# A change to a kernel

A Trainium2 kernel in Tile. Each change is traced through the code before it is run; then its result is given, and at the end why.

## The inputs

From the reference program:

~~~python
D_MODEL = 1024
BATCH = 1
SEQ = 256
DEPTH = 2
EPS = 1e-6
HEAD_DIM = 64
ATTN_Q_HEADS = 8
ATTN_KV_HEADS = 2
ATTN_GROUP = ATTN_Q_HEADS // ATTN_KV_HEADS
ATTN_WIDTH = ATTN_Q_HEADS * HEAD_DIM
KV_WIDTH = ATTN_KV_HEADS * HEAD_DIM
WINDOW = 128
ATTN_BLOCK = WINDOW
ROPE_THETA = 10000.0
SSM_HEADS = 8
SSM_HEAD_DIM = 64
SSM_WIDTH = SSM_HEADS * SSM_HEAD_DIM
SSM_GROUPS = 2
SSM_HEADS_PER_GROUP = SSM_HEADS // SSM_GROUPS
SSM_STATE = 128
CONV_WIDTH = 4
CONV_CH = SSM_WIDTH + 2 * SSM_GROUPS * SSM_STATE
CHUNK = 128
MIX_WIDTH = ATTN_WIDTH + SSM_WIDTH
IN_WIDTH = ATTN_WIDTH + 2 * KV_WIDTH + SSM_WIDTH + CONV_CH + SSM_HEADS
IN_SPLITS = [ATTN_WIDTH,
             ATTN_WIDTH + KV_WIDTH,
             ATTN_WIDTH + 2 * KV_WIDTH,
             ATTN_WIDTH + 2 * KV_WIDTH + SSM_WIDTH,
             ATTN_WIDTH + 2 * KV_WIDTH + SSM_WIDTH + CONV_CH]
FFN_DIM = 2816
N_EXPERTS = 8
TOP_K = 2
EXPERT_DIM = 3584
MOE_BLOCK = 256
N_DENSE = (DEPTH + 1) // 2
~~~

The reference program's inputs, by name, type and shape:

~~~text
x: float32 [1, 256, 1024]
c: float32 [1, 1024]
positions: int32 [1, 256]
ada_w: float32 [2, 1024, 6144]
ada_b: float32 [2, 6144]
norm_mix_g: float32 [2, 1024]
norm_ffn_g: float32 [2, 1024]
w_in: float32 [2, 1024, 2312]
w_out: float32 [2, 1024, 1024]
attn_sinks: float32 [2, 8]
conv_w: float32 [2, 4, 1024]
conv_b: float32 [2, 1024]
dt_bias: float32 [2, 8]
a_log: float32 [2, 8]
d_skip: float32 [2, 8]
ssm_norm_g: float32 [2, 512]
ffn_w_gate: float32 [1, 1024, 2816]
ffn_w_up: float32 [1, 1024, 2816]
ffn_w_down: float32 [1, 2816, 1024]
router_w: float32 [1, 1024, 8]
moe_w_gate: float32 [1, 8, 1024, 3584]
moe_w_up: float32 [1, 8, 1024, 3584]
moe_w_down: float32 [1, 8, 3584, 1024]
final_norm_g: float32 [1024]
~~~

## The kernel

This version passes the check below. Parts that the changes do not touch are left out, as marked.

~~~python
import numpy as np
from contextlib import ExitStack
import concourse.bass as bass
import concourse.tile as tile
from concourse import mybir
F32 = mybir.dt.float32
F32R = mybir.dt.float32r
I32 = mybir.dt.int32
U32 = mybir.dt.uint32
AF = mybir.ActivationFunctionType
OP = mybir.AluOpType
AX = mybir.AxisListType
P = 128
D = 1024
KT = D // P
T = 256
DEPTH = 2
EPS = 1e-6
IN_W = 2312
FFN = 2816
NE = 8
ED = 3584
CAP = P
NEG = -1.0e30
RAW = 2080
RAW_BUFS = 8
SPLIT_BUFS = 5
LOOK = 2
DT_Y = 2
DEC_Y = 1
# ... lines 31 to 37 stand in the diff
TWO_PI = [6.28125, 0.0019340515136718750, 1.25590001e-06, 1.15e-12]
def two_pi_parts():
    left = 2.0 * np.pi
    parts = []
    for bits in (9, 11, 11):
        e = np.floor(np.log2(left))
        q = 2.0 ** (e - bits + 1)
        v = np.floor(left / q) * q
        parts.append(float(v))
        left -= v
    parts.append(float(np.float32(left)))
    return parts
class Weight:
    def __init__(self, parts, nk, width):
        self.parts, self.half, self.width = parts, nk // 2, width
    def _at(self, which, k):
        t = self.parts[k // self.half][which]
        o = (k % self.half) * self.width
        return t[:, o:o + self.width]
    def hi(self, k, a=0, b=None):
        return self._at(0, k)[:, a:b]
    def lo(self, k, a=0, b=None):
        return self._at(1, k)[:, a:b]
class Stream:
    def __init__(self, nc, raw_pool, split_pool, units):
        self.nc, self.raw_pool, self.split_pool, self.units = nc, raw_pool, split_pool, units
        self.loaded = 0
        self.held = 0
        self.spare = []
        self.borrowed = {}
        self.tiles = {}
        self.parts = {}
        self.next = 0
# ... lines 71 to 75 left out
    def pump(self):
        while self.loaded < len(self.units):
            j = self.loaded
            if self.held < RAW_BUFS:
                self.held += 1
                self.load(j, [self.raw_pool.tile([P, RAW], F32, name="raw")])
            else:
# ... lines 83 to 87 left out
                self.load(j, spare[0][1]())
            self.loaded += 1
    def load(self, j, parts):
        base = 0
        loads = self.units[j]["loads"]
        if callable(loads):
            loads = loads()
        for t in parts:
            w = t.shape[-1]
            for a, b, src in loads:
                lo, hi = max(a, base), min(b, base + w)
                if lo >= hi:
                    continue
                dst = t[:, lo - base:hi - base]
                f = src.shape[-1]
                if len(src.shape) == 3 and hi - lo < f:
                    src = src[:, (lo - a) // f, (lo - a) % f:(lo - a) % f + hi - lo]
                elif len(src.shape) == 3:
                    src = src[:, (lo - a) // f:(hi - a) // f]
                    dst = dst.rearrange("p (k f) -> p k f", f=f)
                else:
                    src = src[:, lo - a:hi - a]
                self.nc.sync.dma_start(dst, src)
            base += w
        self.tiles[j] = parts
    def lend(self, limit, parts):
        self.spare.append((limit, parts))
        self.pump()
# ... lines 116 to 123 left out
    def _split(self):
        if self.split_unit is None:
            j = self.split_to
            while j < len(self.units) and self.units[j]["kind"] != "w":
# ... lines 128 to 135 left out
        hi = self.split_pool.tile([P, RAW // 2], F32R, name="hi")
# ... lines 137 to 148 left out
    def near(self):
        j = self.split_to if self.split_unit is None else self.split_unit
        while j < len(self.units) and self.units[j]["kind"] != "w":
            j += 1
        return not any(u["kind"] == "m" for u in self.units[self.next + 2:j])
    def prime(self, n=LOOK):
        while self.split_count < self.used_count + n and self.near() and self._split():
            pass
    def take(self, tag, nk):
# ... lines 158 to 161 left out
        while j not in self.parts or len(self.parts[j]) < 2:
# ... lines 163 to 192 left out
def trunk(ctx, tc, x, c, positions, ada_w, ada_b, norm_mix_g, norm_ffn_g, w_in, w_out, attn_sinks,
# ... lines 194 to 196 left out
    V, A, G, PE = nc.vector, nc.scalar, nc.gpsimd, nc.tensor
    const = ctx.enter_context(tc.tile_pool(name="const", bufs=1))
    raw_pool = ctx.enter_context(tc.tile_pool(name="raws", bufs=RAW_BUFS))
    split_pool = ctx.enter_context(tc.tile_pool(name="splits", bufs=SPLIT_BUFS))
    act = ctx.enter_context(tc.tile_pool(name="act", bufs=1))
    psum = ctx.enter_context(tc.tile_pool(name="psum", bufs=1, space=bass.MemoryType.PSUM))
    def ps(tag):
        return psum.tile([P, 512], F32, name="ps_" + tag, tag=tag, bufs={"w": 3, "m": 3, "d": 1, "a": 1}[tag])
    def bcast_rows(src, n, off=0):
        return bass.AP(tensor=src.tensor, offset=src.offset + off, ap=[[0, P], [1, n]])
# ... lines 207 to 209 left out
    def add_cols(tag, w2d, c0, width):
        for kh in range(2):
            src = w2d[kh * 512:(kh + 1) * 512, c0:c0 + width].rearrange("(k p) f -> p k f", p=P)
            add_w(tag, [(0, 4 * width, src)], 4 * width)
    def add_rows(tag, w2d, r0, nrow):
        src = w2d[r0:r0 + nrow * P, :].rearrange("(k p) f -> p k f", p=P)
        add_w(tag, [(0, nrow * D, src)], nrow * D)
# ... lines 217 to 222 left out
    def win_units(l):
        out_ = []
        for tag, c0, width in WIN:
            if width == 256:
                src = w_in[l, :, c0:c0 + width].rearrange("(k p) f -> p k f", p=P)
                out_.append(lambda s=src, t=tag: add_w((t, l), [(0, 8 * 256, s)], 8 * 256))
            else:
                for kh in range(2):
                    src = w_in[l, kh * 512:(kh + 1) * 512, c0:c0 + width].rearrange("(k p) f -> p k f", p=P)
                    out_.append(lambda s=src, t=tag, w=width: add_w((t, l), [(0, 4 * w, s)], 4 * w))
        return out_
    def ffn_units():
        out_ = []
        def add_d(r0):
            src = ffn_w_down[0, r0:r0 + 256, :].rearrange("(k p) f -> p k f", p=P)
            out_.append(lambda s=src: add_w(("d", "ffn"), [(0, 2048, s)], 2048))
        for c0 in range(0, FFN, 256):
            for wt, tag in ((ffn_w_gate[0], "g"), (ffn_w_up[0], "u")):
                src = wt[:, c0:c0 + 256].rearrange("(k p) f -> p k f", p=P)
                out_.append(lambda s=src, t=tag: add_w((t, "ffn"), [(0, 2048, s)], 2048))
            if c0:
                add_d(c0 - 256)
        add_d(FFN - 256)
        return out_
    def add_ada_half(l, part, k2):
        src = ada_w[l, k2 * 2 * P:(k2 + 1) * 2 * P, 4096 + part * D:4096 + (part + 1) * D].rearrange("(k p) f -> p k f", p=P)
# ... lines 249 to 253 left out
    def add_first(half, k2):
        rows = ada_w[0, k2 * 2 * P:(k2 + 1) * 2 * P, :]
        units.append(dict(kind="raw", tag=("first", half, k2), n=2048, loads=[
            (i * D, (i + 1) * D, rows[:, i * D + half * 512:i * D + half * 512 + 512].rearrange("(k p) f -> p k f", p=P))
# ... lines 258 to 263 left out
    for i, j in enumerate(FIRST):
# ... lines 265 to 267 left out
        for _ in range(FILL[i]):
# ... lines 269 to 276 left out
    n_late = 3 * KT + 4
    ada_at = [n_late * min(i + 1, LATE_FFN) // LATE_FFN - n_late * min(i, LATE_FFN) // LATE_FFN for i in range(n_ffn)]
    n = 0
    for i, f in enumerate(ffn_units()):
        f()
        for _ in range(ada_at[i]):
            if n < 4:
                add_ada_half(0, 1, n)
            else:
                add_ada(1, (n - 4) // KT, (n - 4) % KT)
            n += 1
    for f in win_units(1):
        f()
    wo_units(1)
    kinds = "HLHLHLHL"
    expert_at = {0: 0}
    half = P // 2
    chunks = [(c0, min(1024, ED - c0)) for c0 in range(0, ED, 1024)]
    LAST = len(chunks) - 1
    def add_m(tag, w4d, p, r0, rows, c0, width):
        def loads():
            e = expert_at[p]
            if isinstance(e, int):
                src = w4d[0, e, r0:r0 + rows, c0:c0 + width].rearrange("(k p) f -> p k f", p=P)
            else:
                src = w4d[0, bass.ds(e, 1), r0:r0 + rows, c0:c0 + width].rearrange("e (k p) f -> p (e k) f", p=P)
            return [(0, 2048, src)]
        units.append(dict(kind="w" if kinds[p] == "H" else "m", tag=(tag, p), loads=loads, n=2048))
    def add_down(p, ch):
        c0, width = chunks[ch]
        for r0 in range(c0, c0 + width, 2 * P):
            add_m("d", moe_w_down, p, r0, 2 * P, 0, D)
    even = [(q, ch) for ch in range(LAST + 1) for q in range(2)]
    ahead_by_one = [(0, 0), (0, 1), (1, 0), (0, 2), (1, 1), (0, 3), (1, 2), (1, 3)]
    items = [(p + q, ch) for p, order in ((0, ahead_by_one), (2, even), (4, even), (6, ahead_by_one)) for q, ch in order]
# ... lines 312 to 320 stand in the diff
            for r0 in range(0, D, rows):
                add_m(tag, wt, p, r0, rows, c0, width)
        if pend_d is not None:
            add_down(*pend_d)
        pend_d = (p, ch)
    add_down(*pend_d)
    S = Stream(nc, raw_pool, split_pool, units)
    jp = const.tile([P, P], F32)
    G.iota(jp, pattern=[[1, P]], base=0, channel_multiplier=-1, allow_small_or_imprecise_dtypes=True)
    iota_t = const.tile([P, T], F32)
    G.iota(iota_t, pattern=[[1, T]], base=1, channel_multiplier=0, allow_small_or_imprecise_dtypes=True)
    ident = const.tile([P, P], F32)
    V.tensor_scalar(ident, jp, 0.0, None, op0=OP.is_equal)
    rank_at = const.tile([P, NE], F32)
    G.iota(rank_at, pattern=[[1, NE // 2], [NE // 2, 2]], base=0, channel_multiplier=0, allow_small_or_imprecise_dtypes=True)
    pick8 = const.tile([P, NE], F32)
    V.tensor_reduce(pick8, ident.rearrange("p (i c) -> p c i", i=4)[:, 0:NE, :], axis=AX.X, op=OP.add)
    tri = const.tile([P, P], F32)
    V.tensor_scalar(tri, jp, 0.0, None, op0=OP.is_ge)
    BF = mybir.dt.bfloat16
    before = const.tile([P, P], BF)
    V.tensor_scalar(before, jp, 0.0, None, op0=OP.is_gt)
    masks = act.tile([P, 2, 2 * T], BF, name="masks", tag="masks")
    amask2 = masks[:, 0].rearrange("p (a t) -> p a t", a=2)
    amask4 = masks[:, 1].rearrange("p (a t) -> p a t", a=4)
    dmask4 = const.tile([P, 4, P], BF)
    identb = const.tile([P, P], BF)
    for i in range(2):
        V.tensor_scalar(amask2[:, i, 0:P], jp, 0.0, NEG, op0=OP.is_le, op1=OP.mult)
        V.tensor_scalar(amask2[:, i, P:T], jp, 0.0, NEG, op0=OP.is_gt, op1=OP.mult)
    for i in range(4):
        V.tensor_scalar(amask4[:, i, :], jp, 0.0, NEG, op0=OP.is_gt, op1=OP.mult)
        V.tensor_scalar(dmask4[:, i, :], jp, 0.0, NEG, op0=OP.is_lt, op1=OP.mult)
# ... lines 354 to 360 left out
    iota8 = const.tile([P, NE], F32)
    G.iota(iota8, pattern=[[1, NE]], base=0, channel_multiplier=0, allow_small_or_imprecise_dtypes=True)
    tok1 = const.tile([P, 2], F32)
    G.iota(tok1, pattern=[[P, 2]], base=1, channel_multiplier=1, allow_small_or_imprecise_dtypes=True)
    crow = act.tile([P, D], F32, name="crow", tag="misc")[0:8, 0:P]
    nc.scalar.dma_start(crow, bass.AP(tensor=c.tensor, offset=c.offset, ap=[[P, 8], [1, P]]))
    xtok = act.tile([P, 2, D], F32, name="xtok", tag="A8")
# ... lines 368 to 371 left out
    nc.scalar.dma_start(rows2[0:96, :], bass.AP(tensor=ada_b.tensor, offset=ada_b.offset, ap=[[P, 96], [1, P]]))
    nc.scalar.dma_start(rows2[96:112, :], bass.AP(tensor=norm_mix_g.tensor, offset=norm_mix_g.offset, ap=[[P, 16], [1, P]]))
    S.pump()
    ct = const.tile([P, KT], F32)
# ... lines 376 to 378 left out
    cth = act.tile([P, KT], F32, name="cth", tag="amp", bufs=2)
    A.activation(cth, ct, AF.Tanh)
    V.scalar_tensor_tensor(ct, cth, 1.0, ct, op0=OP.add, op1=OP.mult)
    total = act.tile([P, 2], F32, name="total", tag="ftot")
    for b in range(2):
        junk = act.tile([P, D], F32, name="junk", tag="adar")
        started = A.activation(junk, xtok[:, b, :], AF.Square, accum_out=total[:, b:b + 1])
    with tc.issue_after(started.ins):
        o = 0
        col = {"nmg": 112}
        for nm, t, n in (("nfg", norm_ffn_g, 16), ("ng", ssm_norm_g, 8), ("cb", conv_b, 16), ("cw", conv_w, 64)):
            src = bass.AP(tensor=t.tensor, offset=t.offset, ap=[[P, n], [1, P]])
# ... lines 391 to 398 left out
        nc.scalar.dma_start(pos_i, bass.AP(tensor=positions.tensor, offset=positions.offset, ap=[[1, P], [P, 2]]))
        ifr = const.tile([P, 32], F32)
        nc.scalar.dma_start(ifr, bcast_rows(inv_freq, 32))
        rw = const.tile([P, KT, NE], F32)
        nc.scalar.dma_start(rw, router_w[0].rearrange("(k p) e -> p k e", p=P))
    xT = const.tile([P, KT, T], F32)
# ... lines 405 to 423 left out
        V.tensor_scalar(half, half, 0.5, None, op0=OP.mult)
# ... lines 425 to 456 left out
    def first_step(half, k2):
# ... lines 458 to 461 left out
        for k in range(2):
            for i in range(2):
                q = k * 2 + i
                PE.matmul(p[32 * q:32 * q + 32, :], ct[:, k2 * 2 + k:k2 * 2 + k + 1].to_broadcast([P, 32]),
                          t[:, i * D + k * 512:i * D + (k + 1) * 512], start=(k2 == 0), stop=(k2 == 3))
        S.release(j)
        if k2 == 3:
            ada_ps[1] = act.tile([P, D], F32, name="adar", tag="adar")[:, 0:512]
# ... lines 470 to 481 left out
    def ada_late(l, g, k):
        j, t = S.take_raw(("ada", l, g, k))
        if k == 0:
            ada_acc[g] = act.tile([P, 2048], F32, name="adacc", tag=("A8", "B8", "xbc")[g])
# ... lines 486 to 489 left out
        if k == KT - 1:
# ... lines 491 to 494 left out
    def half_late(l, part, k2):
        j, t = S.take_raw(("adah", l, part, k2))
        if k2 == 0:
            ada_acc[3] = act.tile([P, D], F32, name="adacc", tag="cx")
        acc = ada_acc[3]
        for k in range(2):
            kk = k2 * 2 + k
            tk = t[:, k * D:(k + 1) * D]
# ... lines 503 to 508 left out
        if k2 == 3:
# ... lines 510 to 512 left out
            r = act.tile([P, D], F32, name="adar", tag="adar")
# ... lines 514 to 521 left out
    def ada_out(l, g, p):
        r = act.tile([P, D], F32, name="adar", tag="adar")[:, 0:512]
# ... lines 524 to 530 left out
    def ada_half(l, part, k2):
# ... lines 532 to 535 left out
        for k in range(2):
            kk = k2 * 2 + k
            for i in range(2):
                q = k * 2 + i
                PE.matmul(p[32 * q:32 * q + 32, :], ct[:, kk:kk + 1].to_broadcast([P, 32]),
                          t[:, k * D + i * 512:k * D + (i + 1) * 512], start=(k2 == 0), stop=(k2 == 3))
        S.release(j)
        if k2 == 3:
            r = act.tile([P, D], F32, name="adar", tag="adar")[:, 0:512]
# ... lines 545 to 555 left out
    def rsqrt(ss, scale, n, tag):
# ... lines 557 to 566 left out
        for _ in range(3):
# ... lines 568 to 572 left out
    class Norm:
# ... lines 574 to 582 left out
        def rstd(self):
            if self.total is not None:
                return rsqrt(self.total, 1.0 / D, 2, "n")
# ... lines 586 to 590 left out
            return rsqrt(p2[:, 0:2], 1.0 / D, 2, "n")
# ... lines 592 to 597 left out
    def make_amp(l, which, ks=slice(0, KT)):
        amp = act.tile([P, KT], F32, name="amp", tag="amp", bufs=2)
# ... lines 600 to 602 left out
    def modulate(norm, l, which, amp):
        h = (act.tile([P, KT, T], F32R, name="act_hi", tag="act_hi"), act.tile([P, KT, T], F32R, name="act_lo", tag="act_lo"))
        modulate_part(norm.rstd_bc(), l, which, amp, h, range(KT))
        return h
    def modulate_part(r, l, which, amp, h, ks):
        hi, lo = h
# ... lines 609 to 616 left out
        PE.matmul(o_, s_hi, m_hi, start=start, stop=False, skip_group_check=True)
        PE.matmul(o_, s_hi, m_lo, start=False, stop=False, skip_group_check=True)
        PE.matmul(o_, s_lo, m_hi, start=False, stop=stop, skip_group_check=True)
# ... lines 620 to 622 left out
    def tick(n=1):
        for _ in range(n):
# ... lines 625 to 633 left out
    def drain():
        while chains:
# ... lines 636 to 641 left out
    def feat_half(l, h, tag, banks, kh, mid=None, late=None):
        hi, lo = h
        w = S.take((tag, l), 4)
        for hf in range(2):
            ks = (2 * hf, 2 * hf + 1)
            if len(banks) == 3:
                for k in ks:
                    kk_ = kh * 4 + k
                    mm3(banks[2][0:8, 0:T], w.hi(k, 512, 520), w.lo(k, 512, 520), hi[:, kk_, :], lo[:, kk_, :],
                        kk_ == 0, kk_ == KT - 1)
            for i in range(4):
                b = banks[i // 2][:, (i % 2) * T:(i % 2 + 1) * T]
                for k in ks:
                    kk_ = kh * 4 + k
                    mm3(b, w.hi(k, i * P, (i + 1) * P), w.lo(k, i * P, (i + 1) * P), hi[:, kk_, :], lo[:, kk_, :],
                        kk_ == 0 and i % 2 == 0, kk_ == KT - 1)
# ... lines 658 to 671 left out
    def tok_tile(l, h, tag, width):
        hi, lo = h
        bs = [ps("w"), ps("w")]
        nk = 2048 // width
        for kh in range(KT // nk):
            w = S.take((tag, l), nk)
            for hf in range(2):
                for b in range(2):
                    for k in range(hf * nk // 2, (hf + 1) * nk // 2):
                        kk_ = kh * nk + k
                        mm3(bs[b][:, 0:width], hi[:, kk_, b * P:(b + 1) * P], lo[:, kk_, b * P:(b + 1) * P],
                            w.hi(k), w.lo(k), kk_ == 0, kk_ == KT - 1)
# ... lines 684 to 693 left out
    def mixer(l, h, second=None, third=None):
        xbc = act.tile([P, 8, T], F32, name="xbc", tag="xbc")
# ... lines 696 to 701 left out
        cx = act.tile([P, 2, 512], F32, name="cx", tag="cx")
        qr = act.tile([P, 2, 512], F32, name="qr", tag="qr")
        vtok = misc[:, 0].rearrange("p (b t) -> p b t", b=2)
        kr = act.tile([P, 2, P], F32, name="kr", tag="kr")
        qT = xbc[:, 0:4, :]
# ... lines 707 to 714 left out
        cbm = cx[:, 0].rearrange("p (i t) -> p i t", i=4)
# ... lines 716 to 768 left out
        def attn_unit(n, g, hf, bk):
# ... lines 770 to 784 left out
            for j in range(nh):
                A.activation(smv[:, j, :], bkv[:, j, :], AF.Exp, bias=mx[:, j:j + 1], scale=0.125, accum_out=rs[:, j:j + 1])
# ... lines 787 to 799 left out
            pt = act.tile([P, nb, nh, P], F32, name="pt", tag="pt", bufs=2)
            A.activation(pt.rearrange("p a b t -> p (a b t)"), p_, AF.Copy)
            yield 1
            av = ps("m")
            for j in range(nh):
                o_ = av[64 * (j % 2):64 * (j % 2) + 64, (j // 2) * P:(j // 2 + 1) * P]
                for kb in range(nb):
                    PE.matmul(o_, vtok[:, kb, g * 64:(g + 1) * 64], pt[:, kb, j, :], start=(kb == 0), stop=(kb == nb - 1))
# ... lines 808 to 812 left out
        def q_chain(bsq):
            qrs = {}
            for b in (1, 0):
                qrs[b] = qr[:, b]
# ... lines 817 to 839 left out
        def conv(b0, b1, base):
            for i in range(4):
# ... lines 842 to 845 left out
                acc = xbc[:, ci, :]
# ... lines 847 to 850 left out
            for i in range(base, base + 4, 2):
                th = act.tile([P, 512], F32, name="th", tag="rm", bufs=2)
                xv = xbc[:, i:i + 2, :].rearrange("p i t -> p (i t)")
# ... lines 854 to 858 left out
        def wait_for(*keys):
            while not all(k in ready for k in keys):
                yield 1
        def dt_chain(bx):
            v_, e_, u_, s_, q_, _ = (dv[:, i, :] for i in range(6))
# ... lines 864 to 899 left out
        def bc_chain(b0, b1):
# ... lines 901 to 903 left out
            for ch in range(2):
                for g in range(2):
                    i = ch * 2 + g
                    PE.matmul(cb_ps[:, i * P:(i + 1) * P], xbc[:, 4 + g, ch * P:(ch + 1) * P],
                              xbc[:, 6 + g, ch * P:(ch + 1) * P], start=True, stop=True)
# ... lines 909 to 912 left out
            for g in range(2):
                PE.transpose(bt_ps[:, g * P:(g + 1) * P], xbc[:, 4 + g, 0:P], ident)
# ... lines 915 to 917 left out
        def decay(ch, g):
# ... lines 919 to 925 left out
            mt = act.tile([P, 4, P], F32, name="mt", tag="mt" if ch == 0 else "sm", bufs=2 if ch == 0 else 4)
            mts[ch, g] = mt
            for h4 in range(4):
                hh = ch * 8 + g * 4 + h4
                A.activation(mt[:, h4, :], bc[:, h4 * P:(h4 + 1) * P], AF.Exp, bias=nacs[:, hh:hh + 1])
# ... lines 931 to 936 left out
            G.tensor_tensor(mt, mt, cbm[:, ch * 2 + g, :][:, None, :].to_broadcast([P, 4, P]), op=OP.mult)
            ready.add(("decay", ch, g))
        def x_chain(b0, b1):
# ... lines 940 to 942 left out
            xdd = cx[:, 1]
            for b in range(2):
                p = ps("m")
                for i in range(4):
                    PE.transpose(p[:, i * P:(i + 1) * P], xbc[:, i, b * P:(b + 1) * P], ident)
# ... lines 948 to 961 left out
            for ch in range(2):
# ... lines 963 to 968 left out
                if ch == 1:
                    yoff = ps("m")
                    for g in range(2):
                        PE.matmul(yoff[:, g * 256:(g + 1) * 256], xbc[:, 6 + g, P:T], hp[:, g * 256:(g + 1) * 256],
# ... lines 973 to 980 left out
        def ssm_out(g):
# ... lines 982 to 985 left out
            for ch in range(2):
                A.activation(misc[:, 3], yg[:, ch, :], AF.Square, accum_out=gs[:, g, ch:ch + 1])
# ... lines 988 to 1016 left out
            feat_half(l, h, "bc", bcb, 1)
            spawn(dt_chain(bcb[2]))
            spawn(bc_chain(*bcb[:2]))
            angles()
            feat_half(l, h, "x", xb, 1)
            spawn(x_chain(*xb))
        else:
            S.prime()
            b0, b1, bx = feat_tile(l, h, "bc")
            spawn(dt_chain(bx))
            spawn(bc_chain(b0, b1))
            spawn(x_chain(*feat_tile(l, h, "x")))
        spawn(q_chain(tok_tile(l, h, "q", 512)))
        spawn(k_chain(tok_tile(l, h, "kv", 256)))
        for g in range(2):
            spawn(ssm_out(g))
            spawn(mix_chain(g))
        for g in range(2):
            bz = tok_tile(l, h, f"z{g}", 256)
            for b in range(2):
                zv = zs[:, b, g * 256:(g + 1) * 256]
                A.activation(zv, bz[b][:, 0:256], AF.Tanh, scale=0.5)
                V.scalar_tensor_tensor(zv, zv, 1.0, bz[b][:, 0:256], op0=OP.add, op1=OP.mult)
            ready.add(("z", g))
        mhi = act.tile([P, KT, T], F32R, name="mx_hi", tag="act_hi")
        mlo = act.tile([P, KT, T], F32R, name="mx_lo", tag="act_lo")
        mixed.extend((mhi, mlo))
        ready.add("win")
        return mhi, mlo, ready
    def out_proj(l, m, norm, route=None):
        mhi, mlo, ready = m
        banks = [ps("w"), ps("w"), ps("w"), ps("d")]
        for n, kp in enumerate(WO_ORDER):
            while (("mix", kp) if kp < 2 else ("ssm", kp - 2)) not in ready:
# ... lines 1051 to 1062 stand in the diff
                last = n == 3 and k == 1
                for m_ in range(8):
                    b = banks[m_ // 2][:, (m_ % 2) * T:(m_ % 2 + 1) * T]
                    mm3(b, w.hi(k, m_ * P, (m_ + 1) * P), w.lo(k, m_ * P, (m_ + 1) * P), mhi[:, kk_, :], mlo[:, kk_, :],
                        n == 0 and k == 0 and m_ % 2 == 0, last)
                    if last:
                        V.scalar_tensor_tensor(xT[:, m_, :], b, mod(l, 2)[:, m_:m_ + 1], xT[:, m_, :], op0=OP.mult, op1=OP.add)
                        norm.add(m_)
                        if route:
                            route.add(m_)
                    if m_ == 3:
                        tick()
                S.used()
                tick()
        assert not chains
    def ffn(h, fill):
        hi, lo = h
        fill = list(fill)
        dn = [ps("w"), ps("w"), ps("w"), ps("d")]
        nh = FFN // 256
        count = [0]
        def filler():
            count[0] += 1
            for _ in range(ada_at[count[0] - 1]):
                fill.pop(0)()
        def proj(tag, i):
            b = ps("m")
            w = S.take((tag, "ffn"), 8)
            for hf in range(2):
                for m_ in range(2):
                    for k in range(4 * hf, 4 * hf + 4):
                        mm3(b[:, m_ * T:(m_ + 1) * T], w.hi(k, m_ * P, (m_ + 1) * P), w.lo(k, m_ * P, (m_ + 1) * P),
                            hi[:, k, :], lo[:, k, :], k == 0 and m_ == 0, k == KT - 1)
                S.used()
            filler()
            return b
        def down(i, hh, hl):
            w = S.take(("d", "ffn"), 2)
            for k in range(2):
                for m_ in range(8):
                    mm3(dn[m_ // 2][:, (m_ % 2) * T:(m_ % 2 + 1) * T], w.hi(k, m_ * P, (m_ + 1) * P),
                        w.lo(k, m_ * P, (m_ + 1) * P), hh[:, k, :], hl[:, k, :],
                        i == 0 and k == 0 and m_ % 2 == 0, i == nh - 1 and k == 1)
                S.used()
            filler()
        prev = None
        for i in range(nh):
            g = proj("g", i)
            u = proj("u", i)
            sg = act.tile([P, 512], F32, name="sg", tag="rm", bufs=2)
            A.activation(sg, g, AF.Silu)
            V.tensor_tensor(sg, sg, u, op=OP.mult)
            hh = act.tile([P, 2, T], F32R, name="hh", tag="mt", bufs=2)
            hl = act.tile([P, 2, T], F32R, name="hl", tag="pt", bufs=2)
            sgv = sg.rearrange("p (a b) -> p a b", a=2)
            A.activation(hh, sgv, AF.Copy)
            V.tensor_tensor(hl, sgv, hh.bitcast(F32), op=OP.subtract)
            if prev:
                down(*prev)
            prev = (i, hh, hl)
        down(*prev)
# ... lines 1124 to 1154 stand in the diff
            for src in (htok_h, htok_l):
# ... lines 1156 to 1173 stand in the diff
            V.tensor_tensor(sg, sg, gu[1], op=OP.mult)
# ... lines 1175 to 1188 stand in the diff
        V.tensor_scalar(oht, iota_t, info[:, 0:1], None, op0=OP.is_equal)
        for m_ in range(KT):
            p_ = ps("m")
            PE.matmul(p_[:, 0:T], ys[m_ // 4][:, m_ % 4 * P:(m_ % 4 + 1) * P], oht, start=True, stop=True)
            V.scalar_tensor_tensor(xT[:, m_, :], p_[:, 0:T], mod(1, 5)[:, m_:m_ + 1], xT[:, m_, :], op0=OP.mult, op1=OP.add)
    class Route:
        def __init__(self, amp, norm):
            self.amp, self.norm = amp, norm
        def prepare(self):
            amp, sh = self.amp, mod(1, 3)
            self.diag = [act.tile([P, 4, P], F32, name="diag", tag="mt", bufs=2) for _ in range(2)]
            self.shb = [act.tile([P, 512], F32, name="shb", tag="pt", bufs=2) for _ in range(2)]
            for hf in range(2):
                V.tensor_tensor(self.diag[hf], ident[:, None, :].to_broadcast([P, 4, P]),
                                amp[:, hf * 4:hf * 4 + 4, None].to_broadcast([P, 4, P]), op=OP.mult)
            shw = act.tile([P, 8, KT, NE], F32, name="shw", tag="hp")
            self.rwa = shw[:, 0:4].rearrange("p a k e -> p (a k e)").rearrange("p (k r e) -> p k r e", k=KT, r=4)
            V.tensor_tensor(self.rwa, rw[:, :, None, :].to_broadcast([P, KT, 4, NE]), amp[:, :, None, None].to_broadcast([P, KT, 4, NE]),
                            op=OP.mult)
            self.lb = act.tile([P, NE], F32, name="lb", tag="lb")
            self.mv = act.tile([P, 2, NE, 2], F32, name="mv", tag="mv")
            V.tensor_copy(self.mv[:, :, :, 0], tok1[:, :, None].to_broadcast([P, 2, NE]))
            V.tensor_tensor(shw[:, 4], rw, sh[:, :, None].to_broadcast([P, KT, NE]), op=OP.mult)
            V.tensor_reduce(shw[:, 5, 0], shw[:, 4].rearrange("p k e -> p e k"), axis=AX.X, op=OP.add)
            lb_ps = ps("a")
            with tc.issue_after(mark[1]):
                PE.matmul(lb_ps[:, 0:NE], ones, shw[:, 5, 0], start=True, stop=True)
            with tc.issue_after(mark[0]):
                V.tensor_copy(self.lb, lb_ps[:, 0:NE])
            for hf in range(2):
                p_ = ps("m")
                for k in range(4):
                    kk_ = hf * 4 + k
# ... lines 1222 to 1237 left out
    def moe(route):
# ... lines 1239 to 1251 left out
        gfull = act.tile([P, 2, NE], F32, name="gfull", tag="gfull")
        msk = act.tile([P, 2, NE], BF, name="msk", tag="msk")
        slot = act.tile([P, 2, NE], F32, name="slot", tag="slot")
# ... lines 1255 to 1260 left out
        V.tensor_tensor(oh8, iota8[:, None, None, :].to_broadcast([P, 2, 2, NE]), ix[:, :, 0:2, None].to_broadcast([P, 2, 2, NE]),
                        op=OP.is_equal)
# ... lines 1263 to 1267 left out
        V.scalar_tensor_tensor(slot, pp[:, 0:16].rearrange("p (b e) -> p b e", b=2), 1.0, msk, op0=OP.add, op1=OP.mult)
        htok_h = act.tile([P, 2, D], F32R, name="htok_h", tag="A8")
        htok_l = act.tile([P, 2, D], F32R, name="htok_l", tag="B8")
        def token_rows(hf):
            for hf_, b, p_ in route.xp:
# ... lines 1273 to 1275 left out
                t = act.tile([P, 512], F32, name="ht", tag="rm", bufs=2)
                V.scalar_tensor_tensor(t, p_, r[:, b:b + 1], route.shb[hf], op0=OP.mult, op1=OP.add)
                A.activation(htok_h[:, b, sl], t, AF.Copy)
                (G if (hf, b) != (0, 1) else V).tensor_tensor(htok_l[:, b, sl], t, htok_h[:, b, sl].bitcast(F32), op=OP.subtract)
        def onehot(ps_):
            oh = act.tile([P, 2, 2, P], F32R, name="oh", tag="hp")
            for q, p in enumerate(ps_):
                for b in range(2):
                    col = slot[:, b, 0:1] if p == 0 else pick[:, 0, b, p:p + 1]
                    if kinds[p] == "H":
                        i_ = V.tensor_scalar(oh[:, b, q, :], iota_t[:, 0:P], col, None, op0=OP.is_equal)
                    else:
                        i_ = V.tensor_scalar(oh[:, b, q, :].rearrange("p (c s) -> p c s", c=2),
                                             iota_t[:, None, 0:half].to_broadcast([P, 2, half]), col, None, op0=OP.is_equal)
                    oh_ins[0] = i_.ins
            return oh
# ... lines 1292 to 1304 left out
        V.tensor_tensor(gfull, og8[:, :, 0, :], og8[:, :, 1, :], op=OP.add)
# ... lines 1306 to 1310 left out
        at, gt, both = wide[:, 0], wide[:, 1], wide[:, 2:4]
        keys = act.tile([P, NE, NE], F32, name="keys", tag="sq", bufs=3)
        key, rank, who, cap, over = [keys[:, i] for i in range(5)]
        V.scalar_tensor_tensor(key, iota8, -1.0 / 16, cp[:, 0:8], op0=OP.mult, op1=OP.add)
        V.memset(key[:, 0:1], 4.0 * T)
        V.tensor_tensor(gt, key[:, None, :].to_broadcast([P, NE, NE]), key[:, :, None].to_broadcast([P, NE, NE]), op=OP.is_gt)
        V.tensor_reduce(rank, gt, axis=AX.X, op=OP.add)
        V.tensor_tensor(at, rank[:, None, :].to_broadcast([P, NE, NE]), rank_at[:, :, None].to_broadcast([P, NE, NE]), op=OP.is_equal)
        V.tensor_tensor(gt, at, iota8[:, None, :].to_broadcast([P, NE, NE]), op=OP.mult)
        V.tensor_reduce(who, gt, axis=AX.X, op=OP.add)
        who_i = act.tile([P, NE], I32, name="who_i", tag="who_i")
        V.tensor_copy(who_i, who)
        for p in range(1, NE):
            expert_at[p] = nc.values_load(who_i[0:1, p:p + 1], engines=[mybir.EngineType.SP], min_val=0, max_val=NE - 1)
        pick = act.tile([P, 2, 2, NE], F32, name="pick", tag="dv")
        for i, src in enumerate((slot, gfull)):
# ... lines 1327 to 1330 left out
        V.tensor_scalar(cap, cap, float(half), None, op0=OP.add)
        V.scalar_tensor_tensor(over, cp[:, 0:8], 0.0, cap, op0=OP.add, op1=OP.subtract)
        late_slot = act.tile([P, 2, NE], F32, name="late_slot", tag="eac")
        V.tensor_tensor(late_slot, slot, cap[:, None, :].to_broadcast([P, 2, NE]), op=OP.subtract)
        V.tensor_scalar(late_slot, late_slot, 0.0, None, op0=OP.max)
        cmax = act.tile([P, 1], F32, name="cmax", tag="cmax")
        V.tensor_reduce(cmax, over, axis=AX.X, op=OP.max)
        V.tensor_scalar(cmax, cmax, 0.0, None, op0=OP.max)
        cnt_i = act.tile([P, 1], I32, name="cnt_i", tag="cnt_i")
        V.tensor_copy(cnt_i, cmax)
        inf = act.tile([P, NE, 2], F32, name="inf", tag="inf")
        after_onehot.close()
        def info(ps_, oh):
            n = len(ps_)
            p_ = ps("m")
            for q, p in enumerate(ps_):
                for b in range(2):
                    PE.matmul(p_[:, q * 2:q * 2 + 2], oh[:, b, q, :].bitcast(F32), mv[:, b, p, :], start=(b == 0), stop=(b == 1))
            V.tensor_copy(inf[:, ps_[0]:ps_[0] + n, :], p_[:, 0:2 * n].rearrange("p (q c) -> p q c", q=n))
        xh = act.tile([P, 2, KT, P], F32R, name="xh", tag="act_hi")
        xl = act.tile([P, KT, half], F32, name="xl", tag="masks")
        def gather_part(ps_, oh, k2):
            n = len(ps_)
            banks = []
            for src in (htok_h, htok_l):
                p_ = ps("m")
                banks.append(p_[:, 0:2 * n * P].rearrange("p (k q s) -> p k q s", k=2, q=n))
                for k in range(2):
                    f = k2 * 2 + k
                    for b in range(2):
                        PE.matmul(p_[:, k * n * P:(k + 1) * n * P], src[:, b, f * P:(f + 1) * P],
                                  oh[:, b, 0:n].rearrange("p q s -> p (q s)"), start=(b == 0), stop=(b == 1))
# ... lines 1363 to 1370 left out
        def gather(ps_, oh):
            return [lambda k2=k2: gather_part(ps_, oh, k2) for k2 in range(4)] + [lambda: info(ps_, oh)]
        together = {(0, 1): (1,), (1, LAST): (2, 3), (3, LAST): (4, 5), (5, LAST): (6, 7)}
        S.lend(len(units), lambda: [act.tile([P, 2 * D], F32, name="slot", tag="act_lo")])
        pend = []
        def step_pend():
            if pend:
                pend.pop(0)()
        def projl(tag, p, width, b):
            nk, wide = 2048 // width, width // 2
            for u in range(KT // nk):
                j = S.take_m((tag, p))
                for k in range(nk):
                    kk_ = u * nk + k
                    for c_ in range(2):
                        o_ = k * width + c_ * wide
                        PE.matmul(b[half * c_:half * (c_ + 1), 0:wide], xl[:, kk_, :],
                                  S.col(j, o_, o_ + wide), start=(kk_ == 0), stop=(kk_ == KT - 1), skip_group_check=True)
                S.release(j)
            step_pend()
        def transpl(sg, width):
# ... lines 1392 to 1395 left out
            ht = act.tile([P, nm, 2, half], F32, name="ht", tag="mt", bufs=2)
            A.activation(ht.rearrange("p m c s -> p (m c s)"), p_[:, 0:nm * P], AF.Copy)
            return ht
        def downl(p, ch, y, ht):
            c0, width = chunks[ch]
            nm = width // 2 // P
            for u in range(width // 256):
                j = S.take_m(("d", p))
                for t_ in range(2):
                    ft = u * 2 + t_
                    for c_ in range(2):
                        PE.matmul(y[half * c_:half * (c_ + 1), :], ht[:, ft % nm, ft // nm, :],
                                  S.col(j, t_ * D + c_ * 512, t_ * D + (c_ + 1) * 512), start=(ch == 0 and ft == 0),
                                  stop=(c0 + (ft + 1) * P == ED), skip_group_check=True)
                S.release(j)
        def proj(tag, p, banks, parts=()):
# ... lines 1412 to 1414 left out
            for kh in range(KT // nk):
                w = S.take((tag, p), nk)
                for k in range(nk):
# ... lines 1418 to 1420 left out
                    for n, b in enumerate(banks):
                        cols = (n * 512, (n + 1) * 512)
                        mm3(b, xh[:, 0, kk_, :], xh[:, 1, kk_, :], w.hi(k, *cols), w.lo(k, *cols), kk_ == 0, kk_ == KT - 1)
                    if nb == 2 or k % 2:
                        S.used()
            while parts:
                parts.pop(0)()
            step_pend()
        def transp(sgs):
            out_ = []
            for sg in sgs:
# ... lines 1432 to 1434 left out
                hh = act.tile([P, 4, P], F32R, name="hh", tag="mt", bufs=2)
                hl = act.tile([P, 4, P], F32R, name="hl", tag="pt", bufs=2)
# ... lines 1437 to 1453 left out
        def combine(e, y):
            gcol = inf[:, e, 1:2]
            yh, yl = [], []
            for y_ in (y if kinds[e] == "H" else y[:1]):
                yh.append(act.tile([P, 512], F32R, name="yh", tag="sm", bufs=4))
                yl.append(act.tile([P, 512], F32R, name="yl", tag="sm", bufs=4))
                A.activation(yh[-1], y_, AF.Copy, scale=gcol)
                V.scalar_tensor_tensor(yl[-1], y_, gcol, yh[-1].bitcast(F32), op0=OP.mult, op1=OP.subtract)
            oht = act.tile([P, T], F32R, name="oht", tag="kr")
            V.tensor_scalar(oht, iota_t, inf[:, e, 0:1], None, op0=OP.is_equal)
            def piece(m2):
                p_ = ps("m")
                for k in range(2):
                    m_ = m2 * 2 + k
                    c0 = m_ % 4 * P
                    i, rows = (m_ // 4, slice(0, P)) if kinds[e] == "H" else (0, slice(m_ // 4 * half, (m_ // 4 + 1) * half))
                    PE.matmul(p_[:, k * T:(k + 1) * T], yh[i][rows, c0:c0 + P], oht[rows], start=True, stop=False)
                    PE.matmul(p_[:, k * T:(k + 1) * T], yl[i][rows, c0:c0 + P], oht[rows], start=False, stop=True)
                for k in range(2):
                    m_ = m2 * 2 + k
                    V.scalar_tensor_tensor(xT[:, m_, :], p_[:, k * T:(k + 1) * T], mod(1, 5)[:, m_:m_ + 1], xT[:, m_, :],
                                           op0=OP.mult, op1=OP.add)
            return [lambda m2=m2: piece(m2) for m2 in range(4)]
        def flip(t):
            sg_, p, ch = t
            if kinds[p] == "H":
                hs = transp(sg_)
                return lambda y: down(p, ch, y, hs)
            ht = transpl(sg_[0], chunks[ch][1])
            return lambda y: downl(p, ch, y[0], ht)
        prev = None
        y = {}
        for p, ch in items:
            kind = kinds[p]
# ... lines 1488 to 1501 stand in the diff
                fin = prefinish(p, inf)
            nb = width // 512 if kind == "H" else 1
            g = [ps("w") for _ in range(nb)]
            if kind == "H":
                proj("g", p, g, gather((0,), oh0) if (p, ch) == (0, 0) else ())
            else:
                projl("g", p, width, g[0])
            if prev is not None:
                step = flip(prev)
            u = [ps(t) for t in ("w", "m")[:nb]]
            if kind == "H":
                proj("u", p, u)
            else:
                projl("u", p, width, u[0])
                S.prime(LOOK + 2)
            ahead = together.get((p, ch))
            if ahead:
                oh = onehot(ahead)
            wide = 512 if kind == "H" else width // 2
            sg = []
            for g_, u_ in zip(g, u):
                s_ = act.tile([P, 512], F32, name="sg", tag="rm", bufs=2)
                A.activation(s_[:, 0:wide], g_[:, 0:wide], AF.Silu)
                V.tensor_tensor(s_[:, 0:wide], s_[:, 0:wide], u_[:, 0:wide], op=OP.mult)
                sg.append(s_)
            if final:
                for b in range(2):
                    xbank(1, b, fin[3])
                tail = flip((sg, p, ch))
            if ahead:
                for f in gather(ahead, oh):
                    f()
            if prev is not None:
                step(y[prev[1]])
                if prev[2] == LAST:
                    while pend:
                        step_pend()
                    pend.extend(combine(prev[1], y[prev[1]]))
            if ch == 0:
                y[p] = (ps("d"), ps("a")) if kind == "H" else (ps("m"),)
            prev = (sg, p, ch)
        assert not pend
        finish(p, y[p][0], fin, inf, lambda: tail(y[p]))
    def prefinish(e, inf):
        rows = act.tile([P, 2, D], F32, name="rows", tag="xbc")
        gate, fgb = rows[:, 0, 0:512], rows[:, 1]
        nc.scalar.dma_start(fgb, bcast_rows(final_norm_g, D))
# ... lines 1549 to 1555 left out
        V.tensor_scalar(oht, iota_t, inf[:, e, 0:1], None, op0=OP.is_equal)
# ... lines 1557 to 1561 left out
        p_ = banks[hf, b] = ps(("da"[b], "w")[hf])
# ... lines 1563 to 1565 left out
    def finish(e, y, fin, inf, last_down):
# ... lines 1567 to 1569 left out
        ot = act.tile([P, 2, D], F32, name="ot", tag="A8")
        ss = act.tile([P, 2, 2], F32, name="fss", tag="gs")
        sq = act.tile([P, D], F32, name="fsq", tag="adar")[:, 0:512]
        t = act.tile([P, 512], F32, name="yt", tag="sm", bufs=4)
        yh = act.tile([P, 2, 512], F32R, name="yhs", tag="qr")[:, 0]
        yl = act.tile([P, 512], F32R, name="yl", tag="rm", bufs=2)
        V.scalar_tensor_tensor(t, y, gcol, gate, op0=OP.mult, op1=OP.mult)
        A.activation(yh, t, AF.Copy)
        V.tensor_tensor(yl, t, yh.bitcast(F32), op=OP.subtract)
        for hf in range(2):
            sl = slice(hf * 512, (hf + 1) * 512)
            rows = slice(half * hf, half * (hf + 1))
            for b in range(2):
# ... lines 1583 to 1585 left out
                A.activation(sq, p_, AF.Square, accum_out=ss[:, b, hf:hf + 1])
# ... lines 1587 to 1589 left out
        r = rsqrt(tot, 1.0 / D, 2, "n")
# ... lines 1591 to 1603 left out
    h = (act.tile([P, KT, T], F32R, name="act_hi", tag="act_hi"), act.tile([P, KT, T], F32R, name="act_lo", tag="act_lo"))
# ... lines 1605 to 1607 left out
    def second():
        first_out(1)
        late_vectors()
        amps.append(make_amp(0, 0, slice(4, KT)))
    def third():
        modulate_part(rbc, 0, 0, amps[0], h, range(4, KT))
# ... lines 1614 to 1625 left out
    dn = ffn(h, [lambda k2=k2: half_late(0, 1, k2) for k2 in range(4)] +
             [lambda n=n: ada_late(1, n // KT, n % KT) for n in range(3 * KT)])
# ... lines 1628 to 1644 left out
def kernel(**inputs):
# ... lines 1646 to 1656 left out
    args.append(nc.dram_tensor("out_0", (1, T, D), F32, kind="ExternalOutput").ap())
# ... lines 1658 to 1661 left out
~~~

## The check

Each version is built for the chip and then run in the instruction-level simulator with its race detector on. The run must end, and the outputs must be finite and agree with the reference within bounds. A version can fail by a data race, a semaphore race, a deadlock, NaN or inf, wrong values, a read of memory that it has not written, or a refusal by the build. The simulator fills memory that was never written with NaN and refuses most reads of bytes that still belong to an earlier tile. Tile gives a tile its slot at its first write; tiles of one tag take their slots in the order in which the code first writes them, while other ready work may be reordered; a deadlock over slots is found when the kernel is built.

## Change 1, to the kernel above

~~~diff
--- before.py
+++ after.py
@@ -31,7 +31,6 @@
 ATT_Y = 4
 LATE_I = 1
 SM_LIMIT = 72
-LIMIT = 168
 LATE_LIMIT = 330
 ROWS_LIMIT = 326
 LATE_FFN = 33
@@ -312,9 +311,6 @@
     first_moe = len(units)
     pend_d = None
     for p, ch in items:
-        if (p, ch) == (4, 0):
-            add_down(*pend_d)
-            pend_d = None
         c0, width = chunks[ch]
         rows = 2048 // width * P
         for wt, tag in ((moe_w_gate, "g"), (moe_w_up, "u")):
@@ -1051,12 +1047,12 @@
                 tick()
             if l == 1 and n == 0:
                 assert {"y", "k", "qt"} <= ready
-                S.lend(first_moe + LIMIT, lambda: [act.tile([P, D], F32, name="slot", tag=t) for t in ("cx", "qr")])
+                S.lend(first_moe + LATE_LIMIT, lambda: [act.tile([P, D], F32, name="slot", tag=t) for t in ("cx", "qr")])
             w = S.take(("wo", l), 2)
             if n == 3 and route:
                 route.prepare()
                 S.lend(first_moe + LATE_LIMIT, lambda: [act.tile([P, D], F32, name="slot", tag=t) for t in ("misc", "adar")])
-                S.lend(first_moe + LIMIT, lambda: [act.tile([P, 2 * D], F32, name="slot", tag="xbc")])
+                S.lend(first_moe + ROWS_LIMIT, lambda: [act.tile([P, 2 * D], F32, name="slot", tag="xbc")])
                 S.lend(first_moe + SM_LIMIT, lambda: [act.tile([P, 512], F32, name="slot", tag="sm", bufs=4) for _ in range(4)])
             for k in range(2):
                 kk_ = 2 * kp + k
@@ -1124,31 +1120,24 @@
         assert not fill
         return dn
     def overflow(cnt_i, slot, gfull, htok_h, htok_l):
-        ecol = act.tile([P, 1], F32, name="ecol", tag="ecol")
-        V.memset(ecol, 0.0)
-        cnt = nc.values_load(cnt_i[0:1, 0:1], min_val=0, max_val=T)
+        on = [mybir.EngineType.PE, mybir.EngineType.Activation, mybir.EngineType.DVE, mybir.EngineType.Pool]
+        cnt = nc.values_load(cnt_i[0:1, 0:1], engines=on, min_val=0, max_val=T)
         with tc.If(cnt > 0):
-            with tc.For_i(0, NE, 1) as e:
-                overflow_expert(e, ecol, slot, gfull, htok_h, htok_l)
-    def overflow_expert(e, ecol, slot, gfull, htok_h, htok_l):
-        sel = act.tile([P, NE], F32, name="osel", tag="osel")
-        V.tensor_scalar(sel, iota8, ecol, None, op0=OP.is_equal)
-        junk = act.tile([P, NE], F32, name="ojunk", tag="ojunk")
-        so = act.tile([P, 2], F32, name="oso", tag="oso")
+            for e in range(NE):
+                overflow_expert(e, slot, gfull, htok_h, htok_l)
+    def overflow_expert(e, slot, gfull, htok_h, htok_l):
         mvo = act.tile([P, 2, 2], F32, name="omv", tag="omv")
         oh = act.tile([P, 2, P], F32, name="ooh", tag="kr")
         for b in range(2):
-            V.scalar_tensor_tensor(junk, slot[:, b, :], 1.0, sel, op0=OP.mult, op1=OP.mult, accum_out=so[:, b:b + 1])
             V.tensor_copy(mvo[:, b, 0:1], tok1[:, b:b + 1])
-            V.scalar_tensor_tensor(junk, gfull[:, b, :], 1.0, sel, op0=OP.mult, op1=OP.mult, accum_out=mvo[:, b, 1:2])
-            V.tensor_scalar(oh[:, b, :], iota_t[:, 0:P], so[:, b:b + 1], None, op0=OP.is_equal)
-        V.tensor_scalar(ecol, ecol, 1.0, None, op0=OP.add)
+            V.tensor_copy(mvo[:, b, 1:2], gfull[:, b, e:e + 1])
+            V.tensor_scalar(oh[:, b, :], iota_t[:, 0:P], slot[:, b, e:e + 1], None, op0=OP.is_equal)
         p_ = ps("m")
         for b in range(2):
             PE.matmul(p_[:, 0:2], oh[:, b, :], mvo[:, b, :], start=(b == 0), stop=(b == 1))
         info = act.tile([P, 2], F32, name="oinfo", tag="oinfo")
         V.tensor_copy(info, p_[:, 0:2])
-        xg = act.tile([P, KT, P], F32, name="oxg", tag="xbc")
+        xg = [act.tile([P, 4, P], F32, name="oxg", tag="pt", bufs=2) for _ in range(2)]
         for k in range(KT):
             p_ = ps("m")
             n = 0
@@ -1156,18 +1145,18 @@
                 for b in range(2):
                     PE.matmul(p_[:, 0:P], src[:, b, k * P:(k + 1) * P].bitcast(F32), oh[:, b, :], start=(n == 0), stop=(n == 3))
                     n += 1
-            V.tensor_copy(xg[:, k, :], p_[:, 0:P])
+            V.tensor_copy(xg[k // 4][:, k % 4, :], p_[:, 0:P])
         def load(w, r0, c0):
             t = act.tile([P, 512], F32, name="ow", tag="sm", bufs=4)
-            nc.scalar.dma_start(t, w[0, bass.ds(e, 1), r0:r0 + P, c0:c0 + 512].rearrange("e p f -> p (e f)"))
+            nc.scalar.dma_start(t, w[0, e, r0:r0 + P, c0:c0 + 512])
             return t
-        y = (ps("w"), ps("m"))
+        y = (ps("d"), ps("a"))
         for ch in range(7):
             gu = []
             for w in (moe_w_gate, moe_w_up):
                 b = ps("w")
                 for k in range(KT):
-                    PE.matmul(b, xg[:, k, :], load(w, k * P, ch * 512), start=(k == 0), stop=(k == KT - 1))
+                    PE.matmul(b, xg[k // 4][:, k % 4, :], load(w, k * P, ch * 512), start=(k == 0), stop=(k == KT - 1))
                 gu.append(b)
             sg = act.tile([P, 512], F32, name="osg", tag="mt", bufs=2)
             A.activation(sg, gu[0], AF.Silu)
@@ -1175,14 +1164,13 @@
             p_ = ps("m")
             for j in range(4):
                 PE.transpose(p_[:, j * P:(j + 1) * P], sg[:, j * P:(j + 1) * P], ident)
-            ht = act.tile([P, 512], F32, name="oht_", tag="pt", bufs=2)
+            ht = act.tile([P, 512], F32, name="oht_", tag="mt", bufs=2)
             V.tensor_copy(ht, p_)
             for j in range(4):
                 for n in range(2):
                     PE.matmul(y[n], ht[:, j * P:(j + 1) * P], load(moe_w_down, ch * 512 + j * P, n * 512),
                               start=(ch == 0 and j == 0), stop=(ch == 6 and j == 3))
-        yt = act.tile([P, 2, 512], F32, name="oys", tag="qr")
-        ys = [yt[:, 0], yt[:, 1]]
+        ys = [act.tile([P, 512], F32, name="oys", tag="mt", bufs=2) for _ in range(2)]
         for n in range(2):
             V.tensor_scalar(ys[n], y[n], info[:, 1:2], None, op0=OP.mult)
         oht = act.tile([P, T], F32, name="ooht", tag="sq", bufs=3)
@@ -1488,14 +1476,9 @@
             width = chunks[ch][1]
             final = (p, ch) == items[-1]
             if (p, ch) == (4, 0):
-                flip(prev)(y[prev[1]])
-                pend.extend(combine(prev[1], y[prev[1]]))
-                prev = None
                 while pend:
                     step_pend()
                 overflow(cnt_i, late_slot, gfull, htok_h, htok_l)
-                S.lend(first_moe + LATE_LIMIT, lambda: [act.tile([P, D], F32, name="slot", tag=t) for t in ("cx", "qr")])
-                S.lend(first_moe + ROWS_LIMIT, lambda: [act.tile([P, 2 * D], F32, name="slot", tag="xbc")])
             if final:
                 while pend:
                     step_pend()
~~~

### Trace

1. The hunks in order.
 - `LIMIT = 168` goes.
 - In the unit list, the early `add_down(*pend_d)` at `(4, 0)` goes.
 - In `out_proj`, the loans of tags `cx`, `qr` move to limit 330 and `xbc` to 326.
 - `overflow` loads `cnt` on PE, Activation, DVE and Pool only. Its `For_i` becomes a Python loop over `e` inside the `If`.
 - `overflow_expert` drops `ecol`, `osel`, `ojunk` and `oso` and slices columns `e:e + 1`. `xg` becomes two `pt` tiles.
 - Weight loads index `w[0, e, ...]`. `y` moves from PSUM tags `w`,`m` to `d`,`a`.
 - `oht_` moves from `pt` to `mt`, and `oys` from `qr` to two `mt` tiles.
 - In `moe`, the flush of `prev` before `overflow` and the two new loans after it go.

2. Unit order against use order. A 1024-wide chunk has 4 gate, 4 up and 4 down units; the 512-wide one has 2, 2 and 2. An expert is 3·12 + 6 = 42 units, so four experts are 168, which explains the old `LIMIT`. The list now has gate and up of (4,0) and then down of (3,3). The loop at (4,0) runs `proj("g")`, `flip(prev)`, `proj("u")`, `step(y[prev[1]])`, and `prev` is no longer set to None, so it takes gate, up, down of (3,3). The two orders agree. First trip (0,0): `pend_d` is None and `prev` is None. Last trip (7,3): gate, up, down of (7,2), then the trailing `add_down` for `tail`. Aligned throughout.

3. Do the longer loans collide with a tag's next user? `overflow` was the reader of `xbc` and `qr` at unit 168, and it now names neither. The remaining printed users are `prefinish` (`rows`, tag `xbc`) and `finish` (`yhs`, tag `qr`). The total is 336 units; item (7,3) holds the last 10 (2 + 2 + 4 + 2), so it begins at 326. A loan of `xbc` bounded at 326 is for units used before `prefinish` is called. Units 326 to 329 are gate and up of the last item, so `cx` and `qr` at 330 are consumed before `finish`. The removed second loans had these same limits, so the end of life does not move. How `pump` tests the limit is left out.

4. What is live when `overflow` is entered? At (3,3), `step` ran the down of (2,3) and `combine(2, ...)`. At (4,0), `while pend: step_pend()` empties the four pieces, which frees the `sm` tiles `yh`,`yl` and the `kr` tile. Still live from `prev = (sg, 3, 3)`: one `rm` tile, and `y[3]`, one of three `m` banks with its accumulation unfinished. The overflow code takes no `rm` tile.

5. Do the PSUM banks suffice? `m`: `y[3]` holds one. The info bank, the `xg` banks, the transpose bank and the final banks are each evacuated, so two rotate. `w`: `g` is allocated only after `overflow`, leaving three for `gu`'s two. `d` and `a`: `y[2]` was last read by `combine`'s `A.activation(yh[-1], y_ ...)` and `scalar_tensor_tensor`, both earlier. Inside the loop, `y` of expert 1 waits for `ys` of expert 0 to read `d` and `a`. `y[4]` takes them afterwards. Two live tiles never share a bank, so the `first_mm` clearing that the Trainium skill's PSUM page describes cannot reach the open `y[3]` sums.

6. Do `mt` with 2 buffers and `pt` with 2 buffers deadlock? `pt`: `xg[0]`, `xg[1]` live through one expert. Expert 1's pair waits for expert 0's last gate/up matmul, which depends on no later `pt`. Before the `If`, `hl` of (2,3) was consumed by its down, and (3,3) has not been flipped. `mt`, chunk 0: `sg` in slot 0, `ht` in slot 1. Chunk 1: `sg` waits only for chunk 0's transposes, `ht` for chunk 0's down matmuls. Chunk 6: the two `ys` come after `sg` and `ht` are finished, because `y` is stopped at `ch == 6 and j == 3`. The next expert's `sg` waits for the eight final matmuls reading `ys`. Every wait points backwards.

7. Do the streamed weights starve? `ow` uses `sm`, 4 buffers, one matmul per load. In the code, the Activation queue's work comes in this order: 8 gate loads, 8 up, the Silu, then 8 down. The gate and up loads depend on PE matmuls, which do not need the Silu. No cycle.

8. Are the indices and values equal? The old code summed `slot * sel`, with `sel` one at `iota8 == e`; that is column `e`. `slot` is `late_slot`, [P, 2, NE], so `slot[:, b, e:e + 1]` is a [P, 1] scalar operand. `mvo[:, b, 0:1]` and `1:2` are both written before the matmul. `xg[k // 4][:, k % 4, :]`: k = 0 gives (0,0), k = 3 (0,3), k = 4 (1,0), k = 7 (1,3); write and read use the same expression. `w[0, e, r0:r0 + P, c0:c0 + 512]` is [128, 512], matching the tile. `ys` halves and `m_ // 4` are unchanged.

9. Operand legality. `V.tensor_scalar(ys[n], y[n], ...)` has one PSUM input, and `tensor_tensor(sg, sg, gu[1])` one. The new copies are SBUF to SBUF. No GpSimd access to PSUM appears. Matmul outputs are 512 fp32, one bank.

10. Does adding expert 3 after overflow alter the result? Both only add into `xT` on the Vector engine; the sum is reordered in fp32 rounding only. `inf[:, 3]` was written at (1,LAST), and `overflow` writes its own `oinfo`. `htok_h` and `htok_l` stay read-only.

11. Is SP's absence from `cnt` safe? The body issues Vector, Scalar and Tensor instructions and DMAs from `nc.scalar`; none is on `sync`. So the body's own code puts no SP instruction inside the branch, and the stream's DMAs on SP write raw or loaned tiles, which the body does not touch. Could an SP DMA and a branch DMA confuse a shared completion semaphore? The Trainium skill's DMA page warns that two DMAs in flight on one semaphore can satisfy a wait early. Semaphores here are generated, and no printed line sets them by hand, so nothing shown makes this fault; how the builder accounts for an unentered branch on the engines outside it is not visible. This stays a residual risk.

12. Weighing. Slots, banks, unit order, loan limits and values all close. The riskiest new access is the extended `xbc` loan, closed by limit 326 matching the first unit of the item where `prefinish` writes that tag. The open `y[3]` across the branch is closed by the third `m` bank. The four-engine `If` is the only place not settled from printed lines. The forecast is a pass.

Verdict before the run: it passes the check (chance of passing: 73 in 100).

### Result

The version deadlocked.

~~~text
DeadlockException: Deadlock detected!
Tile hi_14210 (needed by I-14212, InstActivation from kernel.py::139) is waiting for a slot of tag 'hi' (without tag= or offset=, a tile's tag is its name) of pool 'splits' (bufs=5); all of that tag's slots are held by hi_14178, hi_14188, hi_14200, hi_8636, hi_8646.
Tile ps_m_8714 (needed by I-8705, BassTileConditionalBlock from kernel.py::1125) is waiting for a slot of tag 'm' of pool 'psum' (bufs=3); only 1 of that tag's slots is held (by ps_m_7576), but this control-flow block can't start until as many are free as its body uses.
Tile raw_14214 (needed by I-14215, InstDMACopy from kernel.py::109) is waiting for a slot of tag 'raw' (without tag= or offset=, a tile's tag is its name) of pool 'raws' (bufs=8); all of that tag's slots are held by raw_14192, raw_8455, raw_8461, raw_8486, raw_8516, raw_8526, raw_8536, raw_8546.
If the tiles on a line above must be live at the same time, raise bufs= for their tag or give some of them another tag.
  line 1641, in kernel: with tile.TileContext(nc) as tc, ExitStack() as ctx:
~~~

## Why change 1 failed

Another version passed the same check. Against the failing version:

~~~diff
--- before.py
+++ after.py
@@ -311,6 +311,9 @@
     first_moe = len(units)
     pend_d = None
     for p, ch in items:
+        if (p, ch) == (4, 0):
+            add_down(*pend_d)
+            pend_d = None
         c0, width = chunks[ch]
         rows = 2048 // width * P
         for wt, tag in ((moe_w_gate, "g"), (moe_w_up, "u")):
@@ -1148,7 +1151,7 @@
             V.tensor_copy(xg[k // 4][:, k % 4, :], p_[:, 0:P])
         def load(w, r0, c0):
             t = act.tile([P, 512], F32, name="ow", tag="sm", bufs=4)
-            nc.scalar.dma_start(t, w[0, e, r0:r0 + P, c0:c0 + 512])
+            nc.gpsimd.dma_start(t, w[0, e, r0:r0 + P, c0:c0 + 512])
             return t
         y = (ps("d"), ps("a"))
         for ch in range(7):
@@ -1478,6 +1481,11 @@
             if (p, ch) == (4, 0):
                 while pend:
                     step_pend()
+                flip(prev)(y[prev[1]])
+                pend.extend(combine(prev[1], y[prev[1]]))
+                prev = None
+                while pend:
+                    step_pend()
                 overflow(cnt_i, late_slot, gfull, htok_h, htok_l)
             if final:
                 while pend:
~~~

The message blames the conditional block, `with tc.If(cnt > 0):`, for `ps_m_8714`. One of three `m` slots is held, and the block "can't start until as many are free as its body uses". Two free slots did not suffice, so the count appears to be 3; each expert calls `ps("m")` 24 times (1 + 8 + 7 + 8).

The holder `ps_m_7576` is likely `y[3]`, made by `(ps("m"),)` for kind L. At (4,0) the change no longer clears `prev`, so the last down matmuls of expert 3 and `combine(3, ...)` come after `overflow`. They cannot go round it: `downl` needs `ht` of tag `mt`, and `combine` needs `yh`,`yl` of tag `sm`, both tags that the block writes earlier in the code. The block waits for `y[3]`; what ends `y[3]` waits for the block. The full `splits` and `raws` are likely the stream backed up behind it.

The repair's `flip(prev)(y[prev[1]])`, `combine`, `prev = None` and second drain before `overflow` cure it. The repair also moves the weight loads from `nc.scalar` to `nc.gpsimd`, which changes no slot that the message names. Restoring `add_down(*pend_d)` keeps the unit order aligned with that flush. The rule on slots comes from the message.

On a chip. The build stops while the instructions are being ordered, so no program exists and nothing reaches a chip.

The trace in hindsight. Step 5 went wrong: "`m`: `y[3]` holds one ... so two rotate." It let the body take slots one by one, as straight-line code would, without checking how a Tile `If` acquires them. The block is a discrete unit, and by the message it needs its body's slots free before it starts. Step 4 had already named `y[3]` as live on entry; the body's repeated `ps("m")`, the 3 buffers and the removed `prev = None` showed the conflict.

Step 6, "Every wait points backwards", covered, apart from a remark on `pt`, only waits inside the body. It missed that `ht` (`mt`) and `yh` (`sm`), needed to finish `y[3]`, now follow the block. Step 12 repeated the claim that the third bank closes this, and wrongly called the four-engine `If` the only place not settled. Step 2's count of 42 units per expert and its aligned order, and step 3's limits 326 and 330, hold. Step 11's doubt about the engine list is not what the message reports.

To carry over. When work is moved from before a Tile `If` to after it, list each tile live across the block, and check that its tag keeps as many free slots as the body uses, or else that finishing it waits for nothing in the block, such as a tag the body writes first.
